# A change to a kernel

A Trainium2 kernel in raw Bass. Each change is traced through the code before it is run; then its result is given, and at the end why.

## The inputs

From the reference program:

~~~python
D_MODEL = 1024
BATCH = 1
SEQ = 256
DEPTH = 2
CHUNK = 64
N_A_LAYERS = DEPTH // 2
N_B_LAYERS = DEPTH - N_A_LAYERS
MIX_WIDTH = D_MODEL
MEM_TOKENS = 256
MEM_HEADS = 4
MEM_WIDTH = D_MODEL // 4
MEM_HEAD_DIM = MEM_WIDTH // MEM_HEADS
A_WIDTH = MIX_WIDTH - MEM_WIDTH
A_HEADS = 4
A_HEAD_DIM = A_WIDTH // A_HEADS
A_CONV = 4
B_HEAD_DIM = 64
B_HEADS = A_WIDTH // B_HEAD_DIM
B_WIDTH = B_HEADS * B_HEAD_DIM
BAND_CHUNKS = 9
BAND = BAND_CHUNKS * CHUNK
KV_PAD = BAND - CHUNK
MAX_REL = 128
REL_SIZE = MAX_REL + CHUNK
D_FF = ((8 * D_MODEL // 3 + 127) // 128) * 128
FFN_CONV = 3
A_IN = 4 * A_WIDTH + 2 * A_HEADS + MEM_WIDTH
B_IN = B_WIDTH + MEM_WIDTH
EPS = 1e-6
GRID_W = 64
CTX_LEN = 256
NA_HEADS = 8
NA_HEAD_DIM = 64
NA_WIDTH = NA_HEADS * NA_HEAD_DIM
NA_KH = 8
NA_KW = 16
HG_HEADS = 4
HG_KEY_DIM = 128
HG_VAL_DIM = 128
HG_KEY = HG_HEADS * HG_KEY_DIM
HG_VAL = HG_HEADS * HG_VAL_DIM
HG_CHUNK = 32
D_FF_2 = 2816
CONV_W = 3
N_EVEN = (DEPTH + 1) // 2
N_ODD = DEPTH // 2
def setup_inputs(seed=0):
    out = dict(first_inputs(seed))
    for name, value in second_inputs(seed + 1).items():
        if name != "x":
            out[name + "_2"] = value
    return out
def setup_inputs(seed=0):
    import zlib
    import numpy as np
    out = dict(_drawn_inputs(seed))
    spreads = {}
    factors = {'a_conv_b': 6.293,
     'ffn_conv_b': 3.687,
     'norm_mix_w_2': 4.556,
     'norm_ffn_w_2': 5.873,
     'na_rpb_2': 8.0,
     'hg_lb_logits_2': 8.0,
     'hg_norm_w_2': 8.0,
     'od_conv_b_2': 64.0,
     'ffn_conv_b_2': 8.0,
     'final_norm_w_2': 8.228}
    for name, (base, spread) in spreads.items():
        noise = np.random.default_rng([zlib.crc32(name.encode()), seed]).standard_normal(out[name].shape)
        drawn = base * np.exp(spread * noise) if base else spread * noise
        out[name] = __import__('jax').numpy.asarray(drawn.astype(out[name].dtype))
    for name, factor in factors.items():
        out[name] = (out[name] * factor).astype(out[name].dtype)
    return out
~~~

## The kernel

This version passes the check below. Parts that the changes do not touch are left out, as marked.

~~~python
import concourse.bass as bass
from concourse import mybir
from contextlib import ExitStack
FP = mybir.dt.float32
FR = mybir.dt.float32r
U32 = mybir.dt.uint32
ACT = mybir.ActivationFunctionType
ALU = mybir.AluOpType
AXX = mybir.AxisListType.X
P = 128
D = 1024
KB = D // P
T = 256
EPS = 1e-6
FF = 2816
NI = FF // 256
RING = 3
# ... lines 18 to 27 left out
def beside(order, prefix):
    out = []
    for n, name in enumerate(order):
# ... lines 31 to 34 left out
        elif name not in ("b_out0", "b_out1", "-") and name not in order[:n]:
            kind = "tm" if name[:-1] in ("kv_v", "a_v") else "fm"
# ... lines 37 to 40 left out
STREAM = [
    ("mk0", 1, "fm", "ctx"), ("mv0", 1, "tm", "ctx"),
    ("a_qm", 1, "fm", "lat"), *beside(A_BESIDE, None), ("a_qk", 4, "fm", "lat"), ("a_o", 3, "fm", "lat"),
    ("ada_a", 6, "ada", None), ("mk1", 1, "fm", "ctx"), ("ada_a", 2, "ada", None), ("mv1", 1, "tm", "ctx"), ("a_out", 4, "fm", "mix"), ("ffn0", 3 * NI, "ffn", "lat"),
    ("kv_k0", 1, "fm", "lat"), ("b_qm", 1, "fm", "lat2"), *beside(B_BESIDE, "ada_b"),
    ("b_out2", 2, "fm", "mix"), ("ffn1", 3 * NI, "ffn", "lat"),
    ("e_ff0", 1, "fm2", "both"), ("e_fb0", 1, "fm2", "both"), ("ada_bd", 3, "ada", None), ("e_hq0", 1, "fm", "lat"),
    ("e_hi0", 1, "tm2", "both"), ("e_ff1", 1, "fm2", "both"),
    ("e_hg0", 1, "fm", "lat"), ("e_hq1", 1, "fm", "lat"), ("ada_h0", 2, "ada", None),
    ("e_fb1", 1, "fm2", "both"), ("ada_h1", 3, "ada", None), ("e_hi1", 1, "tm2", "both"), ("ada_h2", 3, "ada", None),
    ("e_hg1", 1, "fm", "lat"), ("ada_h3", 1, "ada", None), ("e_nk0", 1, "fm2", "both"), ("ada_h4", 5, "ada", None),
    ("e_nk1", 1, "fm2", "both"), ("ada_h5", 7, "ada", None),
    ("e_nq", 2, "fm", "lat"), ("e_nv", 2, "tm2", "both"),
    ("e_out", 4, "fm", "mix"), ("ffn2", 2, "ffn", "lat"), ("ada_f2", 3, "ada", None), ("ffn2", 3 * NI - 2, "ffn", "lat"),
    ("o_b", 2, "fm", "lat"), ("ada_o", 3, "ada", None), ("o_b", 2, "fm", "lat"),
    ("o_cu", 8, "fm", "lat"), ("o_out", 4, "fm", "mix"),
# ... lines 57 to 65 stand in the diff
        out = jobs.get(name, [])
        if kind == "ada":
            ada[name] = seen
# ... lines 69 to 76 stand in the diff
            split.append(split[-1] + (kind != "ada"))
# ... lines 78 to 87 stand in the diff
B_BEGUN = {n: (6, 7, 0, 1, 2, 3, 4) for n in range(2)}
MODS = [(n, j) for n in ADA for j in JOBS[n]]
ADA_UNITS = {j.unit for _, j in MODS}
DENSE = [v for v in range(NU) if v not in ADA_UNITS]
FILLS = {j.unit for n in ("ada_bd", "ada_o") for j in JOBS[n]}
def prior_job(v):
    return LAST[DENSE[SPLIT[v] - RING]] if SPLIT[v] >= RING else 0
def weight_slot(v):
    return SPLIT[v] % RING
# ... lines 97 to 101 left out
def pieces_beside(order, prefix):
    out = {}
    for n, name in enumerate(order):
# ... lines 105 to 129 left out
def build(nc, io, out):
    JN = JOBS
    with ExitStack() as ctx:
        def sb(name, shape, dt=FP):
            return ctx.enter_context(nc.sbuf_tensor(name, shape, dt))
        def sem(name):
            return ctx.enter_context(nc.semaphore(name))
        raw = [sb(f"raw{i}", [P, 2048]) for i in range(RING)]
        whi = [sb(f"whi{i}", [P, 2048], FR) for i in range(RING)]
# ... lines 139 to 146 stand in the diff
        hd_lo = sb("hd_lo", [P, 2, T], FR)
        vec = sb("vec", [P, NVEC])
        con = sb("con", [P, NCON])
        ones = sb("ones", [P, P])
        gw = sb("gw", [P, KB, 8])
        lb = sb("lb", [P, 4, 2, HGH])
        rs = sb("rs", [P, T])
        var = sb("var", [P, T])
        sc = sb("sc", [P, KB, 14])
        rs_col = sb("rs_col", [P, 2])
        mod_mark = sb("mod_mark", [P, 1])
        mod = sb("mod", [P, 2, 48, 2])
        gain = sb("gain", [P, 5, KB])
        arena_floats = 14848
        arena = sb("arena", [P, arena_floats])
        def area(at, *shape):
            n = 1
            for s in shape:
                n *= s
            assert at + n <= arena_floats, (at, n)
            a = arena[:, at:at + n]
            if len(shape) == 1:
                return a
            if len(shape) == 2:
                return a.rearrange("p (a b) -> p a b", b=shape[1])
            return a.rearrange("p (a b c) -> p a b c", b=shape[1], c=shape[2])
# ... lines 173 to 201 left out
        g_tm = area(12416, 2, 8)
        g_col = area(12432, 2, 4)
        m_sel = area(12440, 4, P)
        f_y = area(8704, 2, T)
# ... lines 206 to 211 stand in the diff
        bqm = area(6656, 2, T)
        band = area(7168, BH, 384)
        ctxx = area(0, KB, T)
        sg = area(2048, KB, T)
# ... lines 216 to 250 left out
        L = [psum("L0"), psum("L1")]
        Dn = [psum(f"D{i}") for i in range(4)]
        M0 = psum("M0")
        N0 = psum("N0")
# ... lines 255 to 276 left out
             for h, qb in paired(BH)]
        T_N = [tile(h, qb, nq, lambda p, c, w: nk[c][p, 0:w], 512,
                    [nv[:, kb, h * 64:h * 64 + 64] for kb in range(4)], 0, (n_p, n_t),
                    rpb_and_zeros(h * 6 + 2 - 2 * qb))
# ... lines 281 to 286 stand in the diff
        raw_full = [sem(f"raw_full{i}") for i in range(RING)]
        ld_mem = [sem(f"ld_mem{i}") for i in range(4)]
        ld_first = [sem(f"ld_first{i}") for i in range(3)]
        raw_used = [sem(f"raw_used{i}") for i in range(RING)]
        unit_hi = sem("unit_hi")
        job_done, job_evac = sem("job_done"), sem("job_evac")
        out_done = sem("out_done")
        dve_step, act_step = sem("dve_step"), sem("act_step")
        R = {n: sem(n) for n in (
            "ones_set", "sc_clear", "cc_ready", "rows_clear", "ada_out", "ada_turned", "ctx_hi", "ctx_lo", "piece_hi", "piece_lo", "sq_done", "ss_done", "rv_done", "rs_done", "t_done",
# ... lines 297 to 303 stand in the diff
        MIX = {"memA": 2, "ml": 4, "memB": 6, "B": 12, "hg": 16, "na": 20, "od": 24}
        N_FINAL = 5
        def pieces(h):
            b = 3 * (h // 2)
            return (b, b + 1, 0) if h % 2 == 0 else (b + 2, b + 1, 64)
        def evacuated(name):
            j = JOBS[name][0]
            return j.banked
        def stored(name):
            return JOBS[name][-1].banked + 1
        def used(v):
            return raw_used[v % RING], v // RING + 1
        def finished(name):
            return JOBS[name][-1].number + 1
        block = ctx.enter_context(nc.Block())
        @block.sync
        def _(sp):
# ... lines 321 to 329 left out
            whole = NU // RING
            with sp.Fori(1, whole) as g:
                for r in range(RING):
                    sp.wait_ge(raw_used[r], g)
                    sp.dma_start(raw[r][:], io["units"][bass.ds(RING * g + r, 1)].rearrange("a p n -> (a p) n")) \
                        .then_inc(raw_full[r], 16)
            for v in range(whole * RING, NU):
                sp.wait_ge(*used(v - RING))
                sp.dma_start(raw[v % RING][:], io["units"][v]).then_inc(raw_full[v % RING], 16)
# ... lines 339 to 343 left out
        def _(gp):
# ... lines 345 to 358 left out
            gp.wait_ge(R["h_lo_done"], KB * 7)
            gp.dma_start(t[:].rearrange("p k n -> p (k n)")[:, 0:1536], io["hcons"]).then_inc(ld["hcons"], 16)
            gp.wait_ge(R["mix_lo_done"], MIX["hg"])
            gp.dma_start(nbias, io["nax"]).then_inc(ld["nbias"], 16)
        @block.scalar
        def _(act):
            A = nc.scalar
            made, stats, applied, copied = [0], [0], [0], [0]
            def hi(v):
                act.wait_ge(raw_full[v % RING], 16 * (v // RING + 1))
                if prior_job(v):
                    act.wait_ge(job_done, prior_job(v))
                A.activation(whi[weight_slot(v)][:], raw[v % RING][:], ACT.Copy).then_inc(unit_hi, 1)
            def rows_out():
                name, j = MODS[copied[0]]
                if copied[0] % 4 == 3:
                    act.wait_ge(*used(j.unit))
                    if copied[0] > 3:
                        act.wait_ge(R["ada_turned"], copied[0] // 4)
                    A.activation(ada_row[:], m_rows, ACT.Copy).then_inc(R["ada_out"], 1)
                copied[0] += 1
            def upto(v):
                while made[0] <= min(v, NU - 1):
                    if made[0] not in ADA_UNITS:
                        hi(made[0])
                    made[0] += 1
            def jobs(name, after=None):
                for n, j in enumerate(JOBS[name]):
                    upto(ahead(j.unit))
                    if after:
                        if LAST[j.unit] == j.number + 1:
                            upto(ahead(j.unit) + 1)
                        act.wait_ge(job_evac, j.banked + 1)
# ... lines 392 to 395 left out
            def root(dst=rs[:]):
                stats[0] += 1
                act.wait_ge(R["rv_done"], stats[0])
                A.activation(dst, var[:], ACT.Sqrt).then_inc(R["rs_done"], 1)
# ... lines 400 to 404 left out
            def apply(shift=None, col=0, before=None):
                base = KB * applied[0]
                applied[0] += 1
                if before:
                    act.wait_ge(job_done, before)
                for k in range(KB):
                    act.wait_ge(R["t_done"], base + k + 1)
                    dst = h_hi[:, k, col:col + T]
                    if shift is None:
                        A.activation(dst, t[:, k, :], ACT.Copy).then_inc(R["h_hi_done"], 1)
                    else:
                        A.activation(dst, t[:, k, :], ACT.Identity, bias=shift(k)).then_inc(R["h_hi_done"], 1)
# ... lines 417 to 422 left out
            def attention(tl, t0, g0, banks, beside={}, after={}, extra={}):
                pairs = len(tl) // 2
                SB_, PT_, OB = banks
                for s in range(pairs + 3):
# ... lines 427 to 437 left out
                    for i in (2 * s, 2 * s + 1):
                        kind, j = beside.get(i, (None, None))
# ... lines 440 to 453 left out
                        kind, j = beside.get(i - 2, (None, None))
                        if kind == 1 and j in after:
                            act.wait_ge(job_evac, j.banked + 1)
                            after[j]()
                    if 0 <= s - 2 < pairs and s % 2:
                        gg = (s - 2) // 2
                        act.wait_ge(R["at_o"], t0 + 4 * gg + 4)
                        A.activation(mix_hi[:, tl[4 * gg]["mix"], :], OB[(g0 + gg) % 2], ACT.Copy) \
                            .then_inc(R["mix_hi_done"], 1)
                    if 0 <= s - 1 < pairs:
# ... lines 464 to 467 left out
                        if w <= T:
                            act.wait_ge(R["at_tp"], g + 2)
                            A.activation(a["t"][:, :, 0:w], Dn[2][:].rearrange("p (a b) -> p a b", b=T)[:, :, 0:w], ACT.Copy) \
                                .then_inc(R["at_pt"], 2)
                        else:
                            for c in range(2):
                                act.wait_ge(R["at_tp"], g + c + 1)
                                A.activation(a["t"][c], PT_[c], ACT.Copy).then_inc(R["at_pt"], 1)
                    for v in held:
                        upto(v)
# ... lines 478 to 518 stand in the diff
            for i in range(4):
                b2 = slice(2 * i, 2 * i + 2)
                act.dma_start(t[:, b2, :], io["mem"][:, b2, :]).then_inc(ld_mem[i], 16)
            for i in range(4):
                b2, c = slice(2 * i, 2 * i + 2), slice(512 * i, 512 * i + 512)
                act.wait_ge(ld_mem[i], 16)
                A.activation(h_hi[:, b2, T:512], t[:, b2, :], ACT.Copy).then_inc(R["ctx_hi"], 1)
# ... lines 526 to 529 left out
                A.activation(whi[0][:, c], raw[0][:, c], ACT.Copy).then_inc(R["piece_hi"] if i < 3 else unit_hi, 1)
# ... lines 531 to 543 left out
            def q_silu(n, j):
                dst = (aq if n < 3 else ak)[:, 2 * (n % 3):2 * (n % 3) + 2, :]
                A.activation(dst, m_y[n % 2], ACT.Silu).then_inc(R["q_silu"], 1)
            def o_sig(n, j):
                dst = ao[:, 2 * n:2 * n + 2, :]
                A.activation(dst, dst, ACT.Sigmoid).then_inc(R["o_sig"], 1)
# ... lines 550 to 562 left out
            def output_gate(n):
                j = JOBS["a_o"][n]
                act.wait_ge(job_evac, j.banked + 1)
# ... lines 566 to 592 left out
            act.wait_ge(R["ml_rv"], MH)
            A.activation(m_v, m_v, ACT.Sqrt).then_inc(R["ml_rs"], 1)
            for i in range(2):
                act.wait_ge(R["ml_h"], 4 * i + 4)
                A.activation(mix_hi[:, 3 * i:3 * i + 3, :], m_hm[:, 3 * i:3 * i + 3, :], ACT.Copy) \
                    .then_inc(R["mix_hi_done"], 1)
# ... lines 599 to 653 left out
            def of(name, half=0):
                act.wait_ge(job_evac, JOBS[name][half].banked + 1)
# ... lines 656 to 658 left out
            for e in range(2 * HGH + 2):
# ... lines 660 to 665 left out
                if 0 < e <= 2 * HGH:
                    act.wait_ge(R["hg_att"], e)
                    A.activation(s_kt.rearrange("p a b -> p (a b)"), Dn[1][:], ACT.Copy).then_inc(R["hg_kdt"], 1)
# ... lines 669 to 709 left out
                if e >= 3 and e % 2 == 1:
                    h = (e - 3) // 2
                    act.wait_ge(R["hg_rv"], h + 1)
                    A.activation(rs[:], var[:], ACT.Sqrt).then_inc(R["hg_rs"], 1)
                    act.wait_ge(R["hg_h"], h + 1)
                    A.activation(mix_hi[:, 4 + h, :], hf[0][:, h, T:512], ACT.Copy).then_inc(R["mix_hi_done"], 1)
# ... lines 716 to 734 left out
            def o_round(n):
                act.wait_ge(R["od_h"], n + 1)
                A.activation(mix_hi[:, 2 * n:2 * n + 2, :], ocv, ACT.Copy).then_inc(R["mix_hi_done"], 1)
# ... lines 738 to 751 left out
        def _(dve):
            V = nc.vector
            steps, made, stats, applied, rounded = [0], [0], [0], [0], [0]
            def step(ins):
                ins.then_inc(dve_step, 1)
                steps[0] = steps[0] + 1
            def sync():
                dve.wait_ge(dve_step, steps[0])
            def lo(v):
                dve.wait_ge(unit_hi, SPLIT[v] + 1)
                w = weight_slot(v)
                V.tensor_tensor(wlo[w][:], raw[v % RING][:], whi[w][:].bitcast(FP), ALU.subtract) \
                    .then_inc(raw_used[v % RING], 1)
            def upto(v):
                while made[0] <= min(v, NU - 1):
                    if made[0] not in ADA_UNITS:
                        lo(made[0])
                    made[0] += 1
            def bank(j):
                return L[j.banked % 2]
            def jobs(name, evac, after={}):
                for n, j in enumerate(JOBS[name]):
                    upto(ahead(j.unit))
                    dve.wait_ge(job_done, j.number + 1)
                    evac(n, j, bank(j)).then_inc(job_evac, 1)
                    if n in after:
                        after[n]()
            def pair(ap):
                return ap.rearrange("p (a b) -> p a b", b=T)
            def stat(dim=D):
                dve.wait_ge(R["ss_done"], stats[0] + 1)
# ... lines 783 to 785 left out
                V.reciprocal(var[:], var[:]).then_inc(R["rv_done"], 1)
            def apply(g, src=None, dst=None, shift=None, col=0, before=None, to_h=True):
                src = x if src is None else src
                dst = t if dst is None else dst
                dve.wait_ge(R["rs_done"], stats[0])
                if before:
                    dve.wait_ge(job_done, before)
                for k in range(KB + 1):
# ... lines 794 to 796 left out
                    if to_h and k:
# ... lines 798 to 800 left out
                        if shift is None:
                            V.tensor_tensor(a, t[:, q, :], b, ALU.subtract).then_inc(R["h_lo_done"], 1)
                        else:
                            V.scalar_tensor_tensor(a, t[:, q, :], shift(q), b, ALU.add, ALU.subtract) \
                                .then_inc(R["h_lo_done"], 1)
# ... lines 806 to 808 left out
            def rows_lo(g, i, col=0):
                for c in (2 * i, 2 * i + 1):
                    dve.wait_ge(R["h_hi_done"], rounded[0] + c + 1)
                    V.scalar_tensor_tensor(h_lo[:, c, col:col + T], x[:, c, :], g(c), h_hi[:, c, col:col + T].bitcast(FP),
                                           ALU.mult, ALU.subtract).then_inc(R["h_lo_done"], 1)
                if i == 3:
                    rounded[0] += KB
            def over_rows(ap):
                return ap.unsqueeze(1).to_broadcast([P, 2, T])
            def conv(y, src, taps, bias, offsets):
                for n, (w, o) in enumerate(zip(taps, offsets)):
                    for c in range(2):
                        if n == 0:
                            ins = V.tensor_scalar(y[:, c, :], src[:, c, :], w(c), bias(c), ALU.mult, ALU.add)
                        else:
                            a, b = (0, T - o) if o > 0 else (-o, T)
                            d = y[:, c, o:T] if o > 0 else y[:, c, 0:T + o]
                            ins = V.scalar_tensor_tensor(d, src[:, c, a:b], w(c), d, ALU.mult, ALU.add)
                        if n == len(taps) - 1 and c == 1:
                            return ins
                        step(ins)
                    sync()
            def attention(tl, t0, g0, mixbase, banks, beside={}, evac=None, after={}):
# ... lines 832 to 834 left out
                for s in range(pairs + 2):
# ... lines 836 to 869 left out
                    for i, kind, j in fillers:
                        if kind == 1:
                            dve.wait_ge(job_done, j.number + 1)
                            evac[j](bank(j)).then_inc(job_evac, 1)
                        if i in after:
                            after[i]()
                    if 0 <= s - 2 < pairs and s % 2:
                        gg = (s - 2) // 2
                        m = tl[4 * gg]["mix"]
                        dve.wait_ge(R["mix_hi_done"], mixbase + gg + 1)
                        V.tensor_tensor(mix_lo[:, m, :], OB[(g0 + gg) % 2], mix_hi[:, m, :].bitcast(FP),
                                        ALU.subtract).then_inc(R["mix_lo_done"], 1)
            def residual(name, gate=None, g=None):
                def rows(n):
                    upto(JOBS[name][-1].unit)
                    dve.wait_ge(job_evac, JOBS[name][n].banked + 1)
                    rows_lo(g, n)
                def evac(n, j, b):
                    if gate is None:
                        dst = x[:, 2 * n:2 * n + 2, :]
                        return V.tensor_tensor(dst, dst, pair(b[:]), ALU.add)
                    d = [x[:, 2 * n + c, :] for c in range(2)]
                    step(V.scalar_tensor_tensor(d[0], b[:, 0:T], gate(2 * n), d[0], ALU.mult, ALU.add))
                    return V.scalar_tensor_tensor(d[1], b[:, T:512], gate(2 * n + 1), d[1], ALU.mult, ALU.add)
                jobs(name, evac, {} if g is None else {n: (lambda n=n: rows(n - 1)) for n in range(1, 4)})
# ... lines 895 to 904 stand in the diff
                    dve.wait_ge(unit_hi, i * 3 + (d0 + r + 1))
                    V.tensor_tensor(wlo[w][:], raw[s][:], whi[w][:].bitcast(FP), ALU.subtract).then_inc(raw_used[s], 1)
                def tap(i, n):
                    def col(c):
# ... lines 909 to 927 stand in the diff
                upto(u0 + 2)
# ... lines 929 to 961 stand in the diff
                    upto(u0 + 3 * i + 4)
                for n in range(4):
                    if n < 3:
                        dve.wait_ge(R["down_done"], 3 * f + n + 1)
                    else:
                        dve.wait_ge(job_done, finished(name))
                    if gate is None:
                        dst = x[:, 2 * n:2 * n + 2, :]
                        part = f_y if n % 2 else f_g
                        step(V.tensor_tensor(part, pair(Dn[n][:]), over_rows(rs[:]), ALU.mult))
                        sync()
                        V.tensor_tensor(dst, dst, part, ALU.add).then_inc(R["x_ready"], 1)
# ... lines 974 to 976 left out
                    else:
                        for c in range(2):
                            dst = x[:, 2 * n + c, :]
# ... lines 980 to 990 left out
            for i in range(4):
# ... lines 992 to 999 left out
                V.tensor_tensor(wlo[0][:, c], raw[0][:, c], whi[0][:, c].bitcast(FP), ALU.subtract) \
                    .then_inc(R["piece_lo"] if i < 3 else raw_used[0], 1)
# ... lines 1002 to 1058 left out
            def output_gate(n):
                j = JOBS["a_o"][n]
                dve.wait_ge(job_done, j.number + 1)
                V.tensor_copy(ao[:, 2 * n:2 * n + 2, :], pair(bank(j)[:])).then_inc(job_evac, 1)
# ... lines 1063 to 1074 left out
            def numerator(h):
                full, half, pr = pieces(h)
# ... lines 1077 to 1090 left out
            def variance(h):
                dve.wait_ge(R["ml_ss"], h + 1)
                sync()
                V.scalar_tensor_tensor(m_v[:, h, :], N0[:, 0:T], 1.0 / MD, m_d2, ALU.mult, ALU.add) \
                    .then_inc(R["ml_post"], 1)
                dve.wait_ge(R["ml_post"], h + 1)
                step(V.tensor_scalar(m_v[:, h, :], m_v[:, h, :], 1e-34, 1e34, ALU.max, ALU.min))
                sync()
                V.reciprocal(m_v[:, h, :], m_v[:, h, :]).then_inc(R["ml_rv"], 1)
# ... lines 1100 to 1114 left out
            dve.wait_ge(R["ml_rs"], 1)
            for h in range(MH):
                full, half, pr = pieces(h)
                hp = slice(pr, pr + 64)
                V.tensor_tensor(m_hm[:, full, :], ao[:, full, :], m_v[:, h, :], ALU.mult).then_inc(R["ml_h"], 1)
                V.tensor_tensor(m_hm[hp, half, :], ao[hp, half, :], m_v[hp, h, :], ALU.mult).then_inc(R["ml_h"], 1)
            for i in range(2):
                b3 = slice(3 * i, 3 * i + 3)
                dve.wait_ge(R["ml_h"], 4 * i + 4)
                dve.wait_ge(R["mix_hi_done"], MIX["memA"] + i + 1)
                V.tensor_tensor(mix_lo[:, b3, :], m_hm[:, b3, :], mix_hi[:, b3, :].bitcast(FP), ALU.subtract) \
                    .then_inc(R["mix_lo_done"], 1)
# ... lines 1127 to 1377 left out
            def short_conv(n):
                dve.wait_ge(job_evac, JOBS["o_cu"][2 * n + 1].banked + 1)
                at = VECS["od_conv"][0] + 8 * n
                if n:
                    dve.wait_ge(R["mix_lo_done"], MIX["na"] + n)
# ... lines 1383 to 1386 left out
            def short_lo(n):
                dve.wait_ge(R["mix_hi_done"], MIX["na"] + n + 1)
                V.tensor_tensor(mix_lo[:, 2 * n:2 * n + 2, :], ocv, mix_hi[:, 2 * n:2 * n + 2, :].bitcast(FP),
                                ALU.subtract).then_inc(R["mix_lo_done"], 1)
            for n, j in enumerate(JOBS["o_cu"]):
                upto(j.unit + 2)
                dve.wait_ge(job_done, j.number + 1)
                c_or_u(n, j, bank(j)).then_inc(job_evac, 1)
                dve.wait_ge(job_evac, j.banked + 1)
# ... lines 1396 to 1408 left out
        def _(pe):
            mm = nc.tensor.matmul
            stats, h_in = [0], [0]
            def mm3(dst, w, h, start, stop):
                for n, (a, b) in enumerate(((0, 0), (0, 1), (1, 0))):
                    ins = mm(dst, w[a], h[b], start=start and n == 0, stop=stop and n == 2, skip_group_check=True)
                return ins
            def job(j, first=False, h_base=None, mixed=None, parts=(0, 1), order=range(KB), mid=None, begin=True, end=True,
                    ready=None):
                s = weight_slot(j.unit)
                w = [r[s][:].rearrange("p (k n) -> p k n", n=256) for r in (whi, wlo)]
                rows = (mix_hi, mix_lo) if j.src == "mix" else (h_hi, h_lo)
                c0, cw = {"lat": (0, T), "lat2": (T, T), "mix": (0, T), "ctx": (T, T), "both": (0, 512)}[j.src]
                if 0 in parts and begin:
                    if ready is None:
                        pe.wait_ge(*used(j.unit))
                    if j.banked >= 2:
                        pe.wait_ge(job_evac, j.banked - 1)
                b = L[j.banked % 2]
                halves = (0,) if j.kind == "fm2" else parts
                def product(part, k, start, stop):
                    if j.kind in ("fm", "ffn"):
                        dst = b[:, part * T:part * T + T]
                        W = [q[:, k, part * P:part * P + P] for q in w]
                        H = [q[:, k, c0:c0 + cw] for q in rows]
                    elif j.kind == "fm2":
                        dst = b[:]
                        W = [q[:, k, j.half * P:j.half * P + P] for q in w]
                        H = [q[:, k, :] for q in rows]
                    else:
                        dst = b[:, part * 256:part * 256 + 256]
                        at = (c0 if j.kind == "tm" else j.half * T) + part * P
                        W = [q[:, k, at:at + P] for q in rows]
                        H = [q[:, k, :] for q in w]
                    return mm3(dst, W, H, start, stop)
                if first:
                    for n, k in enumerate(order):
                        if h_base is not None:
                            pe.wait_ge(R["h_lo_done"], h_base + k + 1)
                        if mixed is not None:
                            pe.wait_ge(R["mix_lo_done"], mixed(k))
                        if ready is not None:
                            ready(k)
                        for part in halves:
                            ins = product(part, k, begin and n == 0 and part == 0, end and n == len(order) - 1)
                        if mid and n == 5:
                            mid()
                else:
                    for part in halves:
                        for k in range(KB):
                            ins = product(part, k, k == 0, k == KB - 1)
                if 1 in parts and end:
                    ins.then_inc(job_done, 1)
# ... lines 1462 to 1475 left out
            def modulate(n, first=False):
# ... lines 1477 to 1479 left out
                pe.wait_ge(raw_full[v % RING], 16 * (v // RING + 1))
# ... lines 1481 to 1485 left out
                ins.then_inc(raw_used[v % RING], 1)
            def sums(i):
                pe.wait_ge(R["sq_done"], 4 * stats[0] + i + 1)
# ... lines 1489 to 1499 left out
            def residual(name, mixed, order=range(KB), late=False, begun={}):
                if name == "e_out":
                    pe.wait_ge(R["mix_lo_done"], MIX["na"])
# ... lines 1503 to 1506 left out
            def attention(tl, t0, g0, mixbase, banks, beside={}, after={}, mixed=None, lead=False):
# ... lines 1508 to 1511 left out
                for s in range(pairs + 2):
                    if s < pairs:
                        for i in (2 * s, 2 * s + 1):
# ... lines 1515 to 1517 left out
                            if a["needs"]:
                                pe.wait_ge(job_evac, stored(a["needs"]))
                            mm(SB_[g % len(SB_)][:, 0:a["w"]], a["q"], a["k"], start=True, stop=True) \
                                .then_inc(R["at_sc"], 1)
                    for i in (2 * s, 2 * s + 1)[lead and s == 0:]:
                        kind, j = beside.get(i, (None, None))
# ... lines 1524 to 1531 left out
                    if 0 <= s - 2 < pairs:
# ... lines 1533 to 1535 left out
                        if s % 2 == 0 and gg >= 2:
                            pe.wait_ge(R["mix_lo_done"], mixbase + gg - 1)
# ... lines 1538 to 1555 left out
            def boundary_sums(i):
                pe.wait_ge(R["sq_done"], 4 * stats[0] + i + 1)
                for k in (2 * i, 2 * i + 1):
                    mm(N0[:, 0:T], ones[:, 0:P], sq[:, k, :], start=k == 0, stop=k == KB - 1, skip_group_check=True)
                pe.wait_ge(R["sg_done"], 2 * i + 2)
                for k in (2 * i, 2 * i + 1):
                    ins = mm(N0[:, T:512], ones[:, 0:P], sg[:, k, :], start=False, stop=k == KB - 1, skip_group_check=True)
                if i == 3:
                    ins.then_inc(R["ss_done"], 1)
# ... lines 1565 to 1583 stand in the diff
                    pe.wait_ge(R["hdl_done"], i + f * NI)
                    w = [q[(w0 + r) % RING][:].rearrange("p (k n) -> p k n", n=D) for q in (whi, wlo)]
                    for kt in range(2):
                        for c in range(KB):
                            ins = mm3(Dn[c // 2][:, (c % 2) * T:(c % 2) * T + T],
                                      [q[:, kt, c * P:c * P + P] for q in w],
                                      [q[:, kt, :] for q in (hd_hi, hd_lo)],
                                      first and kt == 0 and c % 2 == 0, False)
                    ins.then_inc(job_done, 1)
# ... lines 1593 to 1598 stand in the diff
                        for kt in range(2):
                            ins = mm3(Dn[c // 2][:, (c % 2) * T:(c % 2) * T + T],
                                      [q[:, kt, c * P:c * P + P] for q in w],
                                      [q[:, kt, :] for q in (mix_hi, mix_lo)], False, kt == 1)
                        if c % 2 and c < KB - 1:
                            ins.then_inc(R["down_done"], 1)
# ... lines 1605 to 1622 stand in the diff
                    for n in (1, 2, 3):
                        behind(n)
            def first_ready(k):
                pe.wait_ge(R["ctx_lo"], k // 2 + 1)
                if k < 6:
                    pe.wait_ge(R["piece_lo"], k // 2 + 1)
                else:
                    pe.wait_ge(*used(0))
            job(JOBS["mk0"][0], True, ready=first_ready)
# ... lines 1632 to 1634 left out
            def gate_products():
                pe.wait_ge(ld["gate"], 16)
                for tb in range(2):
                    for k in range(KB):
                        ins = mm(M0[:, 8 * tb:8 * tb + 8], t[:, k, tb * P:tb * P + P], gw[:, k, :],
# ... lines 1640 to 1658 left out
            def scores(h):
                full, half, pr = pieces(h)
# ... lines 1661 to 1678 left out
            pe.wait_ge(R["mix_lo_done"], MIX["memA"])
            scores(0)
            job(JOBS["a_o"][1])
            for h in range(MH):
                full, half, pr = pieces(h)
# ... lines 1684 to 1687 left out
                if h:
                    pe.wait_ge(R["ml_post"], h)
# ... lines 1690 to 1696 left out
                mm(N0[:, 0:T], ones[hp, 0:P], m_sq[hp, 1, :], start=False, stop=True).then_inc(R["ml_ss"], 1)
# ... lines 1698 to 1702 left out
            pe.wait_ge(R["ml_post"], MH)
# ... lines 1704 to 1708 left out
            pe.wait_ge(R["rs_done"], stats[0])
# ... lines 1710 to 1725 left out
            def head_sums(h):
                pe.wait_ge(R["hg_sq"], 2 * h + 2)
                mm(N0[:, T:512], ones[:, 0:P], hf[0][:, h, 0:T], start=True, stop=True).then_inc(R["hg_ss"], 1)
            for e in range(2 * HGH):
# ... lines 1730 to 1746 left out
                if e % 4 == 0:
                    pe.wait_ge(job_evac, stored("e_hi0" if e == 0 else "e_hi1"))
# ... lines 1749 to 1774 left out
            pe.wait_ge(R["mix_lo_done"], MIX["hg"])
# ... lines 1776 to 1791 left out
def kernel(**inputs):
# ... lines 1793 to 1815 left out
    ada = [units(a["ada_w_2"][l]) for l in range(2)]
# ... lines 1817 to 1823 left out
    by_name.update(b_q2=np.stack([bw[2], bo[0]]), ada7=np.stack([late[7], bo[1]]))
# ... lines 1825 to 1903 left out
~~~

## The check

Each version is built for the chip and then run in the instruction-level simulator with its race detector on. The run must end, and the outputs must be finite and agree with the reference within bounds. A version can fail by a data race, a semaphore race, a deadlock, NaN or inf, wrong values, a read of memory that it has not written, or a refusal by the build. The simulator fills memory that was never written with NaN and refuses most reads of bytes that still belong to an earlier tile.

## Change 1, to the kernel above

~~~diff
--- before.py
+++ after.py
@@ -57,9 +57,9 @@
     ("ffn3", 2, "ffn", "lat"), ("ada_f3", 2, "ada", None), ("ffn3", 3 * NI - 2, "ffn", "lat"),
 ]
 class Job:
-    def __init__(self, unit, kind, half, src, number, banked):
+    def __init__(self, unit, kind, half, src, number, banked, filled):
         self.unit, self.kind, self.half, self.src = unit, kind, half, src
-        self.number, self.banked = number, banked
+        self.number, self.banked, self.filled = number, banked, filled
 def plan():
     jobs, unit, number, banked, last, ada, seen, split = {}, 0, 0, 0, [], {}, 0, [0]
     for name, units, kind, src in STREAM:
@@ -69,8 +69,8 @@
             seen += units
         for u in range(units):
             for half in range(2 if kind.endswith("2") else 1):
-                fills = kind != "ada" and not (kind == "ffn" and ffn_kind(len(out)) == "down")
-                out.append(Job(unit + u, kind, half, src, number, banked if fills else None))
+                fills = kind not in ("ada", "ffn")
+                out.append(Job(unit + u, kind, half, src, number, banked if fills else None, banked))
                 number += kind != "ada"
                 banked += fills
             last.append(number)
@@ -78,10 +78,6 @@
         jobs[name] = out
         unit += units
     return jobs, unit, last, ada, split
-def ffn_kind(u):
-    if u < 2:
-        return ("g", "u")[u]
-    return ("g", "u", "down")[(u - 2) % 3] if u < 3 * NI - 1 else "down"
 JOBS, NU, LAST, ADA, SPLIT = plan()
 JOBS["e_nv0"], JOBS["e_nv1"] = JOBS["e_nv"][:3], JOBS["e_nv"][3:]
 JOBS["b_out"] = JOBS["b_out0"] + JOBS["b_out1"] + JOBS["b_out2"]
@@ -139,8 +135,8 @@
         wlo = [sb(f"wlo{i}", [P, 2048], FR) for i in range(RING)]
         x = sb("x", [P, KB, T])
         t = sb("t", [P, KB, T])
-        h_hi = sb("h_hi", [P, KB, 512], FR)
-        h_lo = sb("h_lo", [P, KB, 512], FR)
+        h_two = sb("h_two", [P, 2, KB, 512], FR)
+        h_hi, h_lo = h_two[:, 0], h_two[:, 1]
         mix_hi = sb("mix_hi", [P, KB, T], FR)
         mix_lo = sb("mix_lo", [P, KB, T], FR)
         hd_hi = sb("hd_hi", [P, 2, T], FR)
@@ -206,6 +202,7 @@
         f_s = area(9216, 2, T)
         f_h = area(9728, 2, T)
         f_g = area(10240, 2, T)
+        f_a = area(10752, 2, T)
         bk = area(2048, 6, T)
         bv = area(3584, 2, 768)
         bq = area(5120, 6, T)
@@ -281,6 +278,7 @@
                for h, qb in paired(8)]
         shared = JOBS["e_nv1"][0].banked % 2
         T_N[0]["needs"], T_N[3 - shared]["needs"], T_N[2 + shared]["needs"] = "e_nq", "e_nv0", "e_nv1"
+        FB = [L[0], L[1], N0, L[0]]
         NARROW = ([Dn[0], Dn[1]], [Dn[2][:, 0:T], Dn[2][:, T:512]], [N0[:, 0:T], Dn[3][:, 0:T]])
         WIDE = ([Dn[0], Dn[1], L[0], L[1]], [Dn[2][:], Dn[3][:]], [N0[:, 0:T], m_rows])
         ld = {n: sem(f"ld_{n}") for n in ("x", "vec", "con", "gate", "ctx", "band", "nbias", "hcons")}
@@ -297,7 +295,7 @@
             "h_hi_done", "h_lo_done", "rs_turn", "ctx_t", "sg_done", "v1_done", "rs1_done", "x_ready", "mod_ready", "q_silu", "o_sig",
             "gate_tm", "gate_sum", "gate_T", "gate_in", "gate_e", "gate_l", "row_ready", "em_exp", "em_ready",
             "acol_T", "acol_ready", "ml_s", "ml_arg", "ml_e", "ml_mask", "ml_p", "ml_num", "ml_sq", "ml_ss",
-            "ml_post", "ml_rv", "ml_rs", "ml_h", "mix_hi_done", "mix_lo_done", "ffn_act", "hdh_done", "hdl_done", "down_done",
+            "ml_post", "ml_rv", "ml_rs", "ml_h", "mix_hi_done", "mix_lo_done", "ffn_half", "ffn_low", "ffn_free", "ffn_y", "ffn_h", "ffn_act", "hdh_done", "hdl_done", "down_done",
             "at_sc", "at_max", "at_exp", "at_nrm", "at_tp", "at_pt", "at_o", "hgf_sig", "hgq_silu",
             "lb_in", "lb_exp", "hg_fg", "hg_g", "hg_b", "hg_bd", "hg_e", "hg_kd", "hg_vb", "hg_att", "hg_kdt",
             "hg_am", "hg_u", "hg_st", "hg_o", "hg_sq", "hg_ss", "hg_rv", "hg_rs", "hg_h", "od_h")}
@@ -478,41 +476,65 @@
                     if 2 * s + 1 in extra:
                         extra[2 * s + 1]()
             def ffn(name, f, func):
-                j0, u0, b0 = JOBS[name][0].number, JOBS[name][-1].unit - 3 * NI + 1, JOBS[name][0].banked
+                j0, u0 = JOBS[name][0].number, JOBS[name][-1].unit - 3 * NI + 1
                 w0 = weight_slot(JOBS[name][0].unit)
                 def wh(r, i):
                     s = (u0 + r) % RING
                     act.wait_ge(raw_full[s], i * 16 + 16 * ((u0 + r) // RING + 1))
                     act.wait_ge(job_done, i * 3 + (j0 + r - RING + 1))
                     A.activation(whi[(w0 + r) % RING][:], raw[s][:], ACT.Copy).then_inc(unit_hi, 1)
+                def low(i, r, number):
+                    if r % 2 == 0:
+                        act.wait_ge(R["ffn_half"], i * 2 + (2 * NI * f + r // 2 + 1))
+                    else:
+                        act.wait_ge(job_done, number + 1)
+                    if not (f == 0 and isinstance(i, int) and 4 * i + r < 2):
+                        act.wait_ge(R["ffn_free"], i * 4 + (4 * NI * f + r - 1))
+                    A.activation(f_a[:, r % 2, :], FB[r][:, 0:T], ACT.Copy).then_inc(R["ffn_low"], 1)
                 def gate(i):
-                    act.wait_ge(job_evac, i * 2 + (b0 + 1))
+                    act.wait_ge(R["ffn_y"], i + (f * NI + 1))
                     A.activation(f_s, f_y, func).then_inc(R["ffn_act"], 1)
                 def hidden(i, down, to=hd_hi[:]):
-                    act.wait_ge(job_evac, i * 2 + (b0 + 2))
+                    act.wait_ge(R["ffn_h"], i + (f * NI + 1))
                     if down is not None:
                         act.wait_ge(job_done, down)
                     A.activation(to, f_h, ACT.Copy).then_inc(R["hdh_done"], 1)
                 upto(u0 + 2)
+                low(0, 0, j0)
+                low(0, 1, j0)
+                upto(u0 + 3)
                 gate(0)
-                upto(u0 + 3)
+                low(0, 2, j0 + 1)
+                low(0, 3, j0 + 1)
                 hidden(0, None)
                 upto(u0 + 4)
+                low(1, 0, j0 + 2)
+                low(1, 1, j0 + 2)
+                upto(u0 + 5)
                 gate(1)
-                upto(u0 + 5)
+                low(1, 2, j0 + 3)
+                low(1, 3, j0 + 3)
                 upto(u0 + 6)
                 hidden(1, j0 + 5)
                 with act.Fori(2, NI - 1) as i:
                     wh(1, i)
+                    low(i, 0, i * 3 + (j0 - 1))
+                    low(i, 1, i * 3 + (j0 - 1))
+                    wh(2, i)
                     gate(i)
-                    wh(2, i)
+                    low(i, 2, i * 3 + j0)
+                    low(i, 3, i * 3 + j0)
                     wh(3, i)
                     hidden(i, i * 3 + (j0 + 2))
                 made[0] = u0 + 3 * (NI - 1) + 1
                 i = NI - 1
                 upto(u0 + 3 * i + 1)
+                low(i, 0, j0 + 3 * i - 1)
+                low(i, 1, j0 + 3 * i - 1)
+                upto(u0 + 3 * i + 2)
                 gate(i)
-                upto(u0 + 3 * i + 2)
+                low(i, 2, j0 + 3 * i)
+                low(i, 3, j0 + 3 * i)
                 upto(u0 + 3 * i + 3)
                 hidden(i, None, mix_hi[:, 0:2, :])
                 upto(u0 + 3 * i + 4)
@@ -895,10 +917,9 @@
                 if g is not None:
                     rows(3)
             def ffn(name, f, offsets, gate=None, scaled=True, g=None):
-                j0, u0, b0 = JOBS[name][0].number, JOBS[name][-1].unit - 3 * NI + 1, JOBS[name][0].banked
+                u0 = JOBS[name][-1].unit - 3 * NI + 1
                 d0 = SPLIT[JOBS[name][0].unit]
                 at = VECS["ffn_conv"][0] + 8 * NI * f
-                g_bank, u_bank = L[b0 % 2], L[(b0 + 1) % 2]
                 def wl(r, i):
                     s = (u0 + r) % RING
                     w = (d0 + r) % RING
@@ -909,19 +930,37 @@
                         o = i * 8 + (at + 4 * c + n)
                         return vec[:, o:o + 1] if isinstance(i, int) else vec[:, bass.ds(o, 1)]
                     return col
-                def convolve(i, g_job):
-                    dve.wait_ge(job_done, g_job + 1)
-                    if scaled:
-                        conv(f_y, pair(g_bank[:]), [tap(i, n) for n in range(3)], tap(i, 3), offsets) \
-                            .then_inc(job_evac, 1)
-                    else:
-                        step(V.tensor_tensor(f_g, pair(g_bank[:]), over_rows(rs[:]), ALU.mult))
-                        sync()
-                        conv(f_y, f_g, [tap(i, n) for n in range(3)], tap(i, 3), offsets).then_inc(job_evac, 1)
-                def multiply(i, u_job):
-                    dve.wait_ge(job_done, u_job + 1)
+                def whole(i, r, dst):
+                    dve.wait_ge(R["ffn_low"], i * 4 + (4 * NI * f + r + 1))
+                    V.tensor_tensor(dst, FB[r][:, T:512], f_a[:, r % 2, :], ALU.add).then_inc(R["ffn_free"], 1)
+                def convolve(i):
+                    for c in range(2):
+                        y, g_ = f_y[:, c, :], f_g[:, c, :]
+                        whole(i, c, g_)
+                        dve.wait_ge(R["ffn_free"], i * 4 + (4 * NI * f + c + 1))
+                        if not scaled:
+                            step(V.tensor_tensor(g_, g_, rs[:], ALU.mult))
+                            sync()
+                        for n, o in enumerate(offsets):
+                            w = tap(i, n)(c)
+                            if n == 0:
+                                step(V.tensor_scalar(y, g_, w, tap(i, 3)(c), ALU.mult, ALU.add))
+                                sync()
+                                continue
+                            p, q = (0, T - o) if o > 0 else (-o, T)
+                            d = y[:, o:T] if o > 0 else y[:, 0:T + o]
+                            ins = V.scalar_tensor_tensor(d, g_[:, p:q], w, d, ALU.mult, ALU.add)
+                            if n == 2 and c == 1:
+                                ins.then_inc(R["ffn_y"], 1)
+                            else:
+                                step(ins)
+                                sync()
+                def multiply(i):
+                    for c in range(2):
+                        whole(i, 2 + c, f_h[:, c, :])
+                    dve.wait_ge(R["ffn_free"], i * 4 + (4 * NI * f + 4))
                     dve.wait_ge(R["ffn_act"], i + (f * NI + 1))
-                    V.tensor_tensor(f_h, f_s, pair(u_bank[:]), ALU.mult).then_inc(job_evac, 1)
+                    V.tensor_tensor(f_h, f_h, f_s, ALU.mult).then_inc(R["ffn_h"], 1)
                 def hidden(i, h_=hd_hi[:], l_=hd_lo[:]):
                     dve.wait_ge(R["hdh_done"], i + (f * NI + 1))
                     V.tensor_tensor(l_, f_h, h_.bitcast(FP), ALU.subtract).then_inc(R["hdl_done"], 1)
@@ -929,33 +968,33 @@
                 if not scaled:
                     stat()
                     dve.wait_ge(R["rs_done"], stats[0])
-                convolve(0, j0)
+                convolve(0)
                 upto(u0 + 3)
-                multiply(0, j0 + 1)
+                multiply(0)
                 hidden(0)
                 upto(u0 + 4)
-                convolve(1, j0 + 2)
+                convolve(1)
                 upto(u0 + 5)
-                multiply(1, j0 + 3)
+                multiply(1)
                 upto(u0 + 6)
                 hidden(1)
                 n0 = steps[0]
-                per = 5 if scaled else 6
+                per = 5 if scaled else 7
                 with dve.Fori(2, NI - 1) as i:
                     steps[0] = (i - 2) * per + n0
                     wl(1, i)
-                    convolve(i, i * 3 + (j0 - 1))
+                    convolve(i)
                     wl(2, i)
-                    multiply(i, i * 3 + j0)
+                    multiply(i)
                     wl(3, i)
                     hidden(i)
                 steps[0] = n0 + per * (NI - 3)
                 made[0] = u0 + 3 * (NI - 1) + 1
                 i = NI - 1
                 upto(u0 + 3 * i + 1)
-                convolve(i, j0 + 3 * i - 1)
+                convolve(i)
                 upto(u0 + 3 * i + 2)
-                multiply(i, j0 + 3 * i)
+                multiply(i)
                 upto(u0 + 3 * i + 3)
                 hidden(i, mix_hi[:, 0:2, :], mix_lo[:, 0:2, :])
                 if f == 0:
@@ -1565,19 +1604,43 @@
                     stats[0] += 1
             def ffn(name, f, mid=None, behind=sums):
                 jl = JOBS[name]
-                j0, u0, b0 = jl[0].number, jl[-1].unit - 3 * NI + 1, jl[0].banked
+                u0 = jl[-1].unit - 3 * NI + 1
                 w0 = weight_slot(jl[0].unit)
-                def chunk(r, i, which):
+                def wide(w, bank, part, k):
+                    mm(bank[:, T:512], w[1][:, k, part * P:part * P + P], h_hi[:, k, 0:T],
+                       start=k == 0, stop=False, skip_group_check=True)
+                    return mm(bank[:], w[0][:, k, part * P:part * P + P], h_two[:, :, k, 0:T],
+                              start=False, stop=k == KB - 1, skip_group_check=True)
+                def weights(slot):
+                    return [q[slot][:].rearrange("p (k n) -> p k n", n=256) for q in (whi, wlo)]
+                def first_chunk():
+                    pe.wait_ge(*used(jl[0].unit))
+                    pe.wait_ge(job_evac, jl[0].filled)
+                    w = weights(w0)
+                    for k in range(KB):
+                        pe.wait_ge(R["h_lo_done"], h_in[0] + k + 1)
+                        for part in range(2):
+                            ins = wide(w, FB[part], part, k)
+                            if k == KB - 1:
+                                ins.then_inc(job_done if part else R["ffn_half"], 1)
+                        if mid and k == 5:
+                            mid()
+                    h_in[0] += KB
+                def chunk(unit_used, slot, i, which):
+                    pe.wait_ge(*unit_used)
+                    w = weights(slot)
+                    for part in range(2):
+                        r = 2 * which + part
+                        if isinstance(i, int) and i == 0 and r == 2:
+                            pe.wait_ge(R["rv_done"], stats[0])
+                        else:
+                            pe.wait_ge(R["ffn_free"], i * 4 + (4 * NI * f + (r - 2 if r == 3 else r - 3)))
+                        for k in range(KB):
+                            ins = wide(w, FB[r], part, k)
+                        ins.then_inc(job_done if part else R["ffn_half"], 1)
+                def looped(r, i):
                     s = (u0 + r) % RING
-                    pe.wait_ge(raw_used[s], i + ((u0 + r) // RING + 1))
-                    pe.wait_ge(job_evac, i * 2 + (b0 + which - 1))
-                    b = L[(b0 + which) % 2]
-                    w = [q[(w0 + r) % RING][:].rearrange("p (k n) -> p k n", n=256) for q in (whi, wlo)]
-                    for part in range(2):
-                        for k in range(KB):
-                            ins = mm3(b[:, part * T:part * T + T], [q[:, k, part * P:part * P + P] for q in w],
-                                      [q[:, k, 0:T] for q in (h_hi, h_lo)], k == 0, k == KB - 1)
-                    ins.then_inc(job_done, 1)
+                    return (raw_used[s], i + ((u0 + r) // RING + 1)), (w0 + r) % RING
                 def down(r, i, first=False):
                     s = (u0 + r) % RING
                     pe.wait_ge(raw_used[s], i + ((u0 + r) // RING + 1))
@@ -1593,6 +1656,7 @@
                 def last_down():
                     r = 3 * NI - 1
                     pe.wait_ge(*used(u0 + 3 * NI - 1))
+                    pe.wait_ge(R["ffn_free"], 4 * NI * (f + 1))
                     pe.wait_ge(R["hdl_done"], NI * (f + 1))
                     w = [q[(w0 + r) % RING][:].rearrange("p (k n) -> p k n", n=D) for q in (whi, wlo)]
                     for c in range(KB):
@@ -1605,18 +1669,18 @@
                         if c == 5 and behind:
                             behind(0)
                     ins.then_inc(job_done, 1)
-                job(jl[0], True, h_in[0], mid=mid)
-                h_in[0] += KB
-                for j in jl[1:4]:
-                    job(j)
+                first_chunk()
+                chunk(used(jl[1].unit), weight_slot(jl[1].unit), 0, 1)
+                chunk(used(jl[2].unit), weight_slot(jl[2].unit), 1, 0)
+                chunk(used(jl[3].unit), weight_slot(jl[3].unit), 1, 1)
                 down(1, 1, first=True)
                 with pe.Fori(2, NI - 1) as i:
-                    chunk(-1, i, 0)
-                    chunk(0, i, 1)
+                    chunk(*looped(-1, i), i, 0)
+                    chunk(*looped(0, i), i, 1)
                     down(1, i)
                 i = NI - 1
-                chunk(-1, i, 0)
-                chunk(0, i, 1)
+                chunk(*looped(-1, i), i, 0)
+                chunk(*looped(0, i), i, 1)
                 down(1, i)
                 last_down()
                 if behind:
~~~

### Trace

1. The diff in order.
- Job/plan: `filled` is added; ffn jobs now get `banked` None, and `ffn_kind` goes.
- SBUF: `h_two` [P,2,KB,512] replaces `h_hi` and `h_lo`, which become views of it.
- Arena: `f_a` at 10752, 512 floats.
- `FB = [L[0], L[1], N0, L[0]]` is new.
- Semaphores ffn_half, ffn_low, ffn_free, ffn_y and ffn_h are new.
- Scalar ffn: `low` copies the left half of a bank into `f_a`; the gate and hidden waits change; the order of `upto` changes.
- Vector ffn: `whole` adds the right half to `f_a`; convolve and multiply are rewritten; `per` for the unscaled form goes 6 to 7.
- Tensor ffn: `wide`, `first_chunk`, `chunk` and `looped` replace `job` and the old chunk; `last_down` gains a wait on ffn_free.

2. Plan. An ffn used to count 22 filled banks (11 g, 11 u); now it counts none. The count is even, so `L[j.banked % 2]` keeps its parity for later jobs. Job numbers do not change: g0=j0, u0=j0+1, g1=j0+2, u1=j0+3, d0=j0+4, g2=j0+5. `evacuated(name)` would now meet None for an ffn name; any callers among the left-out lines are not visible.

3. Space and views. `h_two` has the same bytes as the two tensors it replaces. `f_a` ends at 11264, below `arena_floats` 14848. `band` (7168 to 11776) covers `f_a`, but it covered `f_y` as well; its load's wait is in left-out lines.

4. `wide`: do the PSUM bits come out right? At k=0 the first product has start=True on `bank[:, T:512]`, clearing the bank's bits and setting those of columns 256 to 511. The second writes `bank[:]` with start=False: columns 0 to 255 have clear bits and are overwritten, 256 to 511 accumulate. This is what the Trainium skill's PSUM page states for `first_mm`. Left holds w_hi·h_hi; right holds w_lo·h_hi + w_hi·h_lo. Their sum is the former three-product result. The output is 512 fp32, one bank. The moving operand `h_two[:, :, k, 0:T]` is 2 by 256 elements per partition, its partitions in dim 0. Legal.

5. Scalar `low` counts. ffn_half rises once per chunk, so (i,0) needs 2i+1 and (i,2) needs 2i+2: this matches `i * 2 + (2 * NI * f + r // 2 + 1)`. Odd r waits on job_done: for i=2 the argument is `i * 3 + (j0 - 1)` = j0+5, g2. For i=10 it is j0+29 for g and j0+30 for u. All agree. Reuse of `f_a[:, r % 2]` at (i,r) needs ffn_free 4i+r-1, exactly the wait. The skipped case is only the first two copies of f=0.

6. Vector side. `whole` reads one PSUM operand and one SBUF operand, which is legal, and waits ffn_low 4i+r+1. The scaled convolve steps 3+2=5 times, the unscaled one 3+2+2=7; both agree with `per`. Overwriting `f_y` at i comes after multiply(i-1) waited on ffn_act, so the Scalar read is done. Overwriting `f_h` comes after hidden(i-1) waited on hdh_done. The final product waits ffn_free 4i+4 before reading `f_h`. These places are ordered.

7. Start-up cycle? Scalar low(0,0) needs first_chunk only. Vector convolve(0) needs low(0,0) and low(0,1). gate(0) needs ffn_y from convolve(0). low(0,2) needs u0's first half, which needs rv_done. Vector `upto(u0 + 3)` needs unit_hi, and Scalar issues that before gate(0). No loop of waits appears.

8. Bank reuse on the Tensor engine, by hand. ffn_free after (i,r) is 4i+r+1, taking f=0. The wait is `i * 4 + (4 * NI * f + (r - 2 if r == 3 else r - 3))`.
- r=1 (L1): the previous user is (i-1,1), freed at 4i-2; the wait is 4i-2. Right.
- r=2 (N0): the previous user is (i-1,2), freed at 4i-1; the wait is 4i-1. Right; at i=0 rv_done covers the statistics' read.
- r=3 (L0): the previous user is (i,0), freed at 4i+1; the wait is 4i+1. Right.
- r=0 (L0): the previous user is (i-1,3), because `FB[3]` is also L[0]. It is freed at 4i. The wait is 4i-3, which is only the freeing of (i-1,0).

9. Does anything else hold back (i,0)? Take i=1. The Tensor queue runs first_chunk, chunk(0,1), then chunk(1,0). At (0,3) it waited ffn_free 1. At (1,0) it waits `1 * 4 + (-3)` = 1, already met. Its other wait is `used(jl[2].unit)`, that is raw_used for unit u0+2, which the Vector engine gives in `upto(u0 + 2)` before convolve(0). Neither says anything about (0,3). The first `wide` of g1, start=True on L0, can therefore follow straight after the last product of (0,3).

10. Who still needs L0 then? Scalar `low(0, 3, j0 + 1)` reads `FB[3][:, 0:T]` after job_done j0+2, behind gate(0), which waits for all of convolve(0). Vector `whole(0, 3)` reads `FB[3][:, T:512]` after that. Neither precedes (1,0) by any semaphore.

11. Middle and last trips. At i=2 the engine has passed `down(1, 1)`, which waits hdl_done 1: hidden of block 0, so ffn_free 4. (2,0) waits 5, yet (1,3) is freed at 8. At i=10 (9,3) is freed at 40; the wait is 37, and the preceding down waits hdl_done 9, which covers block 8 only (36). The gap is present on every trip.

12. Tail: last_down waits `4 * NI * (f + 1)`, so the next jobs on L and the sums on N0 come after every read. first_chunk waits job_evac at `filled`, so the earlier fills of L are drained. Both ends are sound.

13. Weighing. Tensor writes of (i,0) into L0 are unordered against the Scalar and Vector reads of (i-1,3) in the same bank. The skill's PSUM page names such unsynchronised access a bank collision. A race detector should report it from the first ffn, on any schedule. Wrong values would follow from the same overwrite but rank behind it. No deadlock or refusal shows in the printed lines. The forecast is a data race on L[0].

Verdict before the run: it fails with a data race (chance of passing: 4 in 100).

### Result

The version failed with a data race.

~~~text
PsumBankConflict: PSUM bank conflict (core 0): Activation READ(L0) and the earlier PE WRITE(L0) both use PSUM bank 0, partitions 0-31, and nothing orders them: the earlier instruction is PE instruction #1298 and engine Activation is only synchronized with PE instructions through #1282.
Prior Instruction I-5832 :  PE Matmult out=[dt.float32@L0_set:[[512, 128], [1, 512]]] in=[dt.float32r@h_two_set+3584:[[8192, 128], [4096, 2], [1, 256]], dt.float32r@whi2_set+1792:[[2048, 128], [1, 128]]] start_tensor_calc=False stop_tensor_calc=True tile_size=(128, 128) tile_position=(0, 0)  update:S[ffn_half]++1
Current Instruction I-391 : ACT Activation wait:S[ffn_free]>=2 out=[dt.float32@arena_set+11008:[[14848, 128], [1, 256]]] in=[dt.float32@L0_set:[[512, 128], [1, 256]], 0, 1, 0] func=ActivationFunctionType.Copy  update:S[ffn_low]++1
~~~

## Trying a fix

Steps 8 to 10 found it. The ACT line, waiting `S[ffn_free]>=2`, is `low(0, 3, j0 + 1)`; PE #1298, offsets 3584 and 1792, updating `ffn_half`, closes (1,0). Ordering ends at #1282, exactly those sixteen products earlier. A repair can supply `ffn_free` 4i at r=0.

~~~diff
--- before.py
+++ after.py
@@ -1635,5 +1635,5 @@
                             pe.wait_ge(R["rv_done"], stats[0])
                         else:
-                            pe.wait_ge(R["ffn_free"], i * 4 + (4 * NI * f + (r - 2 if r == 3 else r - 3)))
+                            pe.wait_ge(R["ffn_free"], i * 4 + (4 * NI * f + (0, -2, -1, 1)[r]))
                         for k in range(KB):
                             ins = wide(w, FB[r], part, k)
~~~

With r=0 waiting for 4i, `whole(i-1, 3)` has read L0, and it follows the Scalar copy through `ffn_low`. The other three offsets keep their values. No cycle arises: `multiply(i-1)` makes that count before it needs anything of block i, and Scalar issues its two copies before asking for (i,0). The remaining risk is a second fault that this one hid, most likely `f_a` meeting an arena tenant in lines left out. Chance of passing: 85 in 100.

The patched version passed the check.

The run confirms that making r=0 wait for 4i is enough in the simulator; the patched version was not run on a chip. The patch cures the fault: a block's first write to L0 now follows both reads of the bank's previous part. It adds no more order than that and gives up nothing of the change. No other printed wait needed mending for the check to pass. The fear of an `f_a` overlap rested on left-out lines, and the check found none.

## Why change 1 failed

The rule that decides the case is the message's: two engines may use one PSUM bank on the same 32-partition quadrant only if something orders them. The Trainium skill's PSUM page gives the reason: accesses by two engines to one bank and quadrant collide when they fall at the same time. Before the change, `i * 2 + (b0 + which - 1)` on job_evac, and `j.banked - 1` in `job` for blocks 0 and 1, held each chunk until its bank's previous evacuation. A chip could be harmed: (1,0) may also overwrite u0's unread sums (not run).

The trace in hindsight. Steps 8 to 10 decided it, and they hold. The result confirms the Scalar read of step 10. The Vector read of `FB[3][:, T:512]` is exposed by the same code but is not in the message. The patched version, which changes only that wait, supports steps 4, 7 and 12 in the simulator. Step 3 left the load of `band` to left-out lines; step 8's rv_done cover for N0 also leans on partly left-out statistics code.

To carry over. When a change rotates work through PSUM banks, above all through a list in which one bank appears twice, compute for each entry the count at which that bank's latest earlier user is freed. Then check that the producer's wait, or an order given elsewhere, reaches that count.
